# A change to a kernel

A Trainium2 kernel in raw Bass. Each change is traced through the code before it is run; then its result is given, and at the end why.

## The inputs

From the reference program:

~~~python
D_MODEL = 1024
BATCH = 1
SEQ = 256
DEPTH = 2
GRID_W = 64
N_HEADS = 16
N_KV_HEADS = 4
HEAD_DIM = D_MODEL // N_HEADS
GROUP = N_HEADS // N_KV_HEADS
Q_BLOCK = 128
ROPE_THETA = 10000.0
ATTN_QKV = N_HEADS * HEAD_DIM + 2 * N_KV_HEADS * HEAD_DIM
GLA_HEADS = 4
GLA_DK = D_MODEL // 2 // GLA_HEADS
GLA_DV = D_MODEL // GLA_HEADS
GLA_QK = GLA_HEADS * GLA_DK
GLA_V = GLA_HEADS * GLA_DV
GATE_RANK = 16
GATE_TAU = 16.0
GLA_CHUNK = 64
GLA_IN = 2 * GLA_QK + 2 * GLA_V + 2 * GATE_RANK
D_FF = 4 * D_MODEL
N_MIXERS = 2
N_ATTN = (DEPTH + 1) // 2
N_GLA = DEPTH // 2
EPS = 1e-6
N_ATTN_HEADS = 8
ATTN_HEAD_DIM = 64
ATTN_WIDTH = N_ATTN_HEADS * ATTN_HEAD_DIM
MOBA_BLOCK = 256
MOBA_TOPK = 3
Q_CHUNK = 16
CONV_WIDTH = 512
CONV_K = 3
N_BRANCH = 2
SPLIT_SIZES = (ATTN_WIDTH, ATTN_WIDTH, ATTN_WIDTH, CONV_WIDTH, CONV_WIDTH, CONV_WIDTH, D_MODEL, D_MODEL)
IN_COLS = sum(SPLIT_SIZES)
SPLIT_POINTS = tuple(int(s) for s in np.cumsum(SPLIT_SIZES)[:-1])
PEER_HEADS = 8
def setup_inputs(seed=0):
    out = dict(first_inputs(seed))
    for name, value in second_inputs(seed + 1).items():
        if name != "x":
            out[name + "_2"] = value
    return out
def setup_inputs(seed=0):
    import zlib
    import numpy as np
    out = dict(_drawn_inputs(seed))
    spreads = {}
    factors = {'attn_q_norm': 3.731, 'attn_k_norm': 3.43, 'norm2_g_2': 2.878, 'final_g_2': 2.91}
    for name, (base, spread) in spreads.items():
        noise = np.random.default_rng([zlib.crc32(name.encode()), seed]).standard_normal(out[name].shape)
        drawn = base * np.exp(spread * noise) if base else spread * noise
        out[name] = __import__('jax').numpy.asarray(drawn.astype(out[name].dtype))
    for name, factor in factors.items():
        out[name] = (out[name] * factor).astype(out[name].dtype)
    return out
~~~

## The kernel

This version passes the check below. Parts that the changes do not touch are left out, as marked.

~~~python
import math
from contextlib import ExitStack, contextmanager
import numpy as np
import concourse.bass as bass
from concourse import mybir
ALU = mybir.AluOpType
ACT = mybir.ActivationFunctionType
AX = mybir.AxisListType
F32 = mybir.dt.float32
F32R = mybir.dt.float32r
U32 = mybir.dt.uint32
P = 128
D = 1024
S = 256
T = S // P
KC = D // P
HALF = 512
EPS = 1e-6
SLOTS = 4
PANEL = 4096
PIECE = PANEL // 4
# ... lines 22 to 39 left out
    def __init__(self, eng, sem):
        self.eng, self.sem, self.n = eng, sem, 0
# ... lines 42 to 61 left out
    def turn(self):
        assert self.n == 0, "clear it ahead of the loop"
        yield
        self.clear()
class Stage:
    def __init__(self, nc, K, mem, name):
        K.stages += 1
        self.nc, self.K, self.mem, self.name, self.used = nc, K, mem, f"{name}{K.stages}", 0
    def sb(self, name, shape, dt=F32):
        return self.mem.enter_context(self.nc.sbuf_tensor(f"{self.name}_{name}", shape, dt))
    def ps(self, name, shape, dt=F32):
        return self.mem.enter_context(self.nc.psum_tensor(f"{self.name}_{name}", shape, dt))
    def sem(self, name):
        self.used += 1
        return self.mem.enter_context(self.nc.semaphore(f"{self.name}_{name}", num=STAGE_SEMS + self.used - 1))
    def pool_sem(self, name):
        self.K.pool_sems += 1
        return self.mem.enter_context(self.nc.semaphore(f"{self.name}_{name}",
# ... lines 80 to 83 left out
def stage(nc, K, name):
    with ExitStack() as mem:
        st = Stage(nc, K, mem, name)
        yield st
        nc.all_engine_barrier(sems_to_clear=range(STAGE_SEMS, STAGE_SEMS + st.used))
def columns(w, n):
    return w[:, n * HALF:(n + 1) * HALF].rearrange("(k p) n -> p k n", p=P)
def ring_view(K, slot, k=KC):
    return K.ring[:, slot, :].rearrange("p (k n) -> p k n", k=k)
def begin_ring(nc, K):
    K.loaded = K.used = 0
    nc.all_engine_barrier(sems_to_clear=range(K.ring_in[0].num, K.ada_out.num + 1))
def start_panels(dma, K, panels, split_done=None, first=None):
    for src, k in panels:
        before = K.loaded - SLOTS
# ... lines 99 to 105 left out
    first = K.used
# ... lines 107 to 110 left out
class Parts:
    def __init__(self, mem, nc, name, shape):
        self.hi, self.lo = (mem.enter_context(nc.sbuf_tensor(f"{name}_{n}", shape, F32R)) for n in ("hi", "lo"))
def rest_of(dve, out_lo, a, hi):
    return dve.tensor_tensor(out_lo, a, hi.bitcast(F32), ALU.subtract)
def three_passes(pe, out, lhs, rhs, at, to, start, stop, **more):
    pe.matmul(out, at(lhs.hi), to(rhs.hi), start=start, stop=False, **more)
    pe.matmul(out, at(lhs.hi), to(rhs.lo), start=False, stop=False, **more)
    return pe.matmul(out, at(lhs.lo), to(rhs.hi), start=False, stop=stop, **more)
def setup(nc, K, A, first_panels):
    with stage(nc, K, "setup") as st:
        root = st.sb("root", [P, 1])
        loaded, made, gpsimd_own = map(st.sem, ("loaded", "made", "gpsimd_own"))
        with nc.Block(no_gpsimd_drain=True) as block:
            @block.sync
            def _(sp):
                sp.dma_start(K.x[:], A.x[0].rearrange("(t p) d -> p t d", p=P)).then_inc(loaded, 16)
                start_panels(sp, K, first_panels)
                sp.wait_ge(loaded, 16)
            @block.gpsimd
            def _(pool):
                own = Chain(pool, gpsimd_own)
                own(pool.memset(K.ident[:], 0.0))
                pool.affine_select(out=K.ident[:], in_=K.ident[:], compare_op=ALU.not_equal, fill=1.0,
                                   base=0, pattern=[[-1, P]], channel_multiplier=1).then_inc(made, 1)
            @block.scalar
            def _(act):
                act.wait_ge(made, 1)
                act.activation(root[:], K.ident[:, 0:1], ACT.Sqrt)
def row_of(K, layer, n):
    return K.ada_dram[layer, n:n + 1, :].partition_broadcast(P)
# ... lines 142 to 152 stand in the diff
        squared, ms_done, std_done, scaled, xn_done, turned, hi_done, loaded, stored, dve_own = map(
            st.sem, ("squared", "ms_done", "std_done", "scaled", "xn_done", "turned", "hi_done", "loaded",
                     "stored", "dve_own"))
        def bank(n):
            return tp[:, n, :].rearrange("p (k n) -> p k n", k=4)
        with nc.Block(no_gpsimd_drain=True) as block:
# ... lines 159 to 177 left out
            def _(dve):
                own = Chain(dve, dve_own)
                own(dve.tensor_tensor_reduce(squares[:, 0, :], K.x[:, 0, :], K.x[:, 0, :], 1.0, 0.0,
                                             ALU.mult, ALU.add, ssq[:, 0:1]))
                dve.wait_ge(squared, 1)
                dve.tensor_scalar(ms[:], ssq[:], 1.0 / D, EPS, ALU.mult, ALU.add).then_inc(ms_done, 1)
                dve.wait_ge(std_done, 1)
# ... lines 185 to 192 stand in the diff
                            out=xn[:, t, f:f + HALF], in0=K.x[:, t, f:f + HALF], scalar=rstd[:, t:t + 1],
                            in1=rows[:, f:f + HALF], op0=ALU.mult,
                            op1=ALU.mult).then_inc(xn_done if plain else scaled, 1)
                    for f in () if plain else (0, HALF):
                        dve.wait_ge(scaled, 2 * t + f // HALF + 1)
                        dve.tensor_tensor(xn[:, t, f:f + HALF], xn[:, t, f:f + HALF], K.mod[:, 1, f:f + HALF],
                                          ALU.add).then_inc(xn_done, 1)
                for n in range(2 * T if hT else 0):
                    dve.wait_ge(hi_done, n + 1)
                    rest_of(dve, halves(hT.lo, n), bank(n), halves(hT.hi, n))
            @block.tensor
            def _(pe):
                for n in range(2 * T if hT else 0):
                    t, h = n // 2, n % 2
                    pe.wait_ge(xn_done, n + 1)
                    for k in range(4):
# ... lines 209 to 279 stand in the diff
    if piece >= PIECES:
        act.wait_ge(piece_free, piece - PIECES + 1)
    act.activation(w.hi[:, piece % PIECES, :], K.ring[:, i % SLOTS, c * PIECE:(c + 1) * PIECE],
                   ACT.Copy).then_inc(hi_done, 1)
def chunk_of(K, i, m):
    return ring_view(K, i % SLOTS)[:, :, m * P:(m + 1) * P]
def rest_of_piece(dve, K, w, i, c, piece, hi_done, split_done):
# ... lines 287 to 297 stand in the diff
    assert K.loaded == panels[0] + SLOTS
    K.loaded = panels[0] + 2 * PAIRS
    layer, c, rows_ada, bias = conditions
    ROWS = ADA // P
    STEPS = 2
    LOADS = ROWS // STEPS
    EACH = ROWS // TURNS
# ... lines 305 to 311 stand in the diff
        c_row = st.sb("c_row", [P, D])
        ada_bias = st.sb("ada_bias", [P, ROWS])
        turn_sums = st.sb("turn_sums", [P, EACH])
        ada_in = [st.pool_sem(f"ada_in{n}") for n in range(2)]
        (hid_full, relu_done, act2_done, in_hi, in_split, out_hi, out_split, hidden_hi, hidden_split, act_used,
# ... lines 317 to 322 stand in the diff
            return w_out[bass.ds(n * HALF, HALF), :].rearrange("(k p) n -> p k n", p=P)
        def raw_in(g, m):
            return ring_view(K, slot_in[g])[:, :, m * P:(m + 1) * P]
        def raw_out(g, m):
            return ring_view(K, slot_out[g], 4)[:, m, :]
        def by_row(a):
            return a.rearrange("p (k n) -> p k n", k=KC)
        with nc.Block() as block:
# ... lines 331 to 353 left out
            def _(pool):
                def load(n, slot):
# ... lines 356 to 359 left out
                with pool.Fori(1, LOADS // 2) as j:
                    for slot in range(2):
                        pool.wait_ge(summed, STEPS * (2 * j + (slot - 1)))
                        load(j, slot)
            @block.tensor
            def _(pe):
                for t in range(T):
# ... lines 367 to 480 stand in the diff
        self.ssq = st.sb("tail_ssq", [P, T, 2])
        self.ms, self.std, self.rstd = (st.sb(f"tail_{n}", [P, T]) for n in ("ms", "std", "rstd"))
        self.root_of_one = st.sb("tail_root_of_one", [P, 1])
        (self.summed, self.added, self.squared, self.ms_done, self.std_done, self.xn_done, self.turned, self.hi_done,
         self.rows_in) = map(st.sem, ("tail_summed", "tail_added", "tail_squared", "tail_ms_done", "tail_std_done",
                                      "tail_xn_done", "tail_turned", "tail_hi_done", "tail_rows_in"))
    def sync(self, sp, gain):
        sp.dma_start(self.rows, gain.partition_broadcast(P)).then_inc(self.rows_in, 16)
    def last_pieces(self, pe, lhs, w, first, split_done, bank_ready):
        buffers = w.hi.shape[1]
# ... lines 491 to 513 left out
    def scalar(self, act):
        def square(t, h):
            act.wait_ge(self.added, 2 * t + h + 1)
            f = h * HALF
            act.activation(self.squares[:, t, f:f + HALF], self.K.x[:, t, f:f + HALF], ACT.Square,
                           accum_out=self.ssq[:, t, h:h + 1]).then_inc(self.squared, 1)
        def root(t):
            act.wait_ge(self.ms_done, t + 1)
            act.activation(self.std[:, t:t + 1], self.ms[:, t:t + 1], ACT.Sqrt).then_inc(self.std_done, 1)
        def high(n):
            act.wait_ge(self.turned, n + 1)
            act.activation(halves(self.hT.hi, n), self.bank(n).rearrange("p (k n) -> p k n", k=4),
                           ACT.Copy).then_inc(self.hi_done, 1)
# ... lines 527 to 542 left out
        def mean(t):
            dve.wait_ge(self.squared, 2 * t + 2)
            own(dve.tensor_scalar(self.ms[:, t:t + 1], self.ssq[:, t, 0:1], self.ssq[:, t, 1:2], 1.0 / D, ALU.add,
                                  ALU.mult))
            dve.tensor_scalar(self.ms[:, t:t + 1], self.ms[:, t:t + 1], EPS, None, ALU.add).then_inc(self.ms_done, 1)
# ... lines 548 to 556 left out
        def low(n):
            dve.wait_ge(self.hi_done, n + 1)
            rest_of(dve, halves(self.hT.lo, n), self.bank(n).rearrange("p (k n) -> p k n", k=4),
                    halves(self.hT.hi, n))
# ... lines 561 to 574 left out
def gla(nc, K, A, memory, csum, gain, own_panels, out_panels, following):
    KINDS = ("k", "q", "v", "v", "gate", "gate")
    PANELS = len(KINDS)
    PIECES_IN = 4 * PANELS
    ALL = PIECES_IN + 8
    BUFFERS = 4
    hT, shared, keysT = memory.hT, memory.shared, memory.keysT
    panels = take_panels(K, PANELS + 2)
# ... lines 583 to 593 left out
        ssq, ms, std, rstd = (st.sb(n, [P, GLA_H, T]) for n in ("ssq", "ms", "std", "rstd"))
        sums = st.ps("sums", [P, 2, T, HALF])
        more = st.ps("more", [P, 4, HALF])
# ... lines 597 to 600 left out
            def first(name, shape):
                return early.enter_context(nc.sbuf_tensor(f"{st.name}_{name}", shape, F32))
# ... lines 603 to 622 left out
        def turn(n):
            return more[:, (2, 3, 0, 1)[n], :]
# ... lines 625 to 633 left out
            st.sem, ("hi_done", "split_done", "piece_used", "bank_free", "made", "decayed", "summed", "exped",
                     "ke_done", "kd_done", "qe_done", "turned", "moved"))
# ... lines 636 to 644 left out
        with nc.Block(no_gpsimd_drain=True) as block:
# ... lines 646 to 667 left out
                def keep(a, where, base, mult, step, op):
                    own(pool.affine_select(out=a, in_=a, compare_op=op, fill=0.0, base=base,
                                           pattern=[[step, where]], channel_multiplier=mult))
# ... lines 671 to 887 left out
                def high(half):
                    for t in range(T):
                        n = 2 * half + t
                        act.wait_ge(out_turned, n + 1)
                        act.activation(oT.hi[:, 4 * half:4 * half + 4, t * P:(t + 1) * P],
                                       more[:, n, :].rearrange("p (k n) -> p k n", k=4), ACT.Copy).then_inc(out_hi, 1)
# ... lines 894 to 1041 left out
    PANELS, PIECES_IN, ALL, BUFFERS = 3, 12, 20, 4
    PAIRS = N_HEADS // 2
    GROUPS = ((0, 8), (1, N_KV), (0, 8))
    hT, shared, keysT = memory.hT, memory.shared, memory.keysT
    panels = take_panels(K, PANELS + 2)
    scale = HD ** -0.5
# ... lines 1048 to 1050 left out
        rows = st.sb("rows", [P, D])
# ... lines 1052 to 1054 left out
        squares, xs, crossed = (st.sb(n, [P, T, HALF]) for n in ("squares", "xs", "crossed"))
# ... lines 1056 to 1059 left out
        ms, std, rstd = (st.sb(n, [P, 3, T, 8]) for n in ("ms", "std", "rstd"))
        top, shift, total, inverse = (st.sb(n, [P, 4 * PAIRS]) for n in ("top", "shift", "total", "inverse"))
        sums = st.ps("sums", [P, 2, T, HALF])
        more = st.ps("more", [P, 4, HALF])
# ... lines 1064 to 1071 left out
            st.sem, ("hi_done", "split_done", "piece_used", "small_in", "squared", "ms_done", "std_done", "taken",
                     "v_moved", "rotated", "turned_in", "moved_in"))
        (scored, shift_done, exp_done, normed, turned, moved, pv_done, o_hi, o_moved, dve_own) = map(
            st.sem, ("scored", "shift_done", "exp_done", "normed", "turned", "moved", "pv_done", "o_hi", "o_moved",
                     "dve_own"))
# ... lines 1077 to 1092 left out
        def turn(h):
            return more[:, 2 + h % 2, :].rearrange("p (k n) -> p k n", k=T)
# ... lines 1095 to 1100 left out
        with nc.Block(no_gpsimd_drain=True) as block:
# ... lines 1102 to 1113 left out
            def _(pool):
                side.gpsimd(pool)
# ... lines 1116 to 1228 left out
                def root(g):
                    act.wait_ge(ms_done, g + 1)
                    heads = GROUPS[g][1]
                    act.activation(std[:, g, :, 0:heads], ms[:, g, :, 0:heads], ACT.Sqrt).then_inc(std_done, 1)
# ... lines 1233 to 1255 left out
                def high(pair):
                    act.wait_ge(pv_done, pair + 1)
                    act.activation(hT.hi[:, pair, :], o_of(pair), ACT.Copy).then_inc(o_hi, 1)
# ... lines 1259 to 1398 left out
def block_one(nc, K, A, memory):
    gains = A.norm_mix, A.norm_mlp
    def gain(kind, layer):
# ... lines 1402 to 1412 left out
    hT = memory.hT
    begin_ring(nc, K)
    setup(nc, K, A, [])
    norm(nc, K, gain(0, 0), hT=hT, panels=wide(w_qkv, (0, 2)))
    attention(nc, K, A, memory, gain(1, 0), own_panels=wide(w_qkv, (1,)),
# ... lines 1418 to 1424 stand in the diff
    mlp(nc, K, hT, A.mlp_w_in[1], A.mlp_w_out[1], conditions(1), following=wide(A.w_in_2[0], range(SLOTS)),
        rows=[(memory.shared[:, 0, :], A.final_norm.rearrange("(a n) -> a n", a=1).partition_broadcast(P)),
              (memory.shared[:, 1, :], row_of(K, 0, SCALE1)),
# ... lines 1428 to 1434 stand in the diff
        self.whole = st.sb("whole", [P, 3 * P], mybir.dt.int32)
        self.few = st.sb("few", [P, TOPK], mybir.dt.int32)
        self.own_sem = st.sem("tables_own")
    def gpsimd(self, pool):
        own = Chain(pool, self.own_sem)
# ... lines 1440 to 1448 left out
def mix(nc, K, A, l, hT, shared, keysT, first_panels, own_panels, following):
    kinds = ["q", "k", "v", "b", "c", "h", 0, 1, 2, 3]
    PANELS = len(kinds)
    panels = take_panels(K, PANELS + 2)
    FIRST, EVERY = 9, 3
    BUFFERS = 4
    scale = HD ** -0.5
    sub_keys = A.keys_turned[l]
    with stage(nc, K, "mix") as st:
        turned = {n: st.sb(n, [P, 4, S]) for n in ("q", "k", "b", "c", "h")}
# ... lines 1459 to 1463 left out
        top, shift, total, inverse = (st.sb(n, [P, 2 * MH]) for n in ("top", "shift", "total", "inverse"))
        conv_cols = st.sb("conv_cols", [P, CONV_K, 4])
        part = st.sb("part", [P, 4, S])
# ... lines 1467 to 1469 left out
        yc.hi, yc.lo = hT.hi[:, 0:4, :], hT.lo[:, 0:4, :]
        sums = st.ps("sums", [P, 2, 2, HALF])
        scores = st.ps("scores", [P, 2, HALF])
        rest = st.ps("rest", [P, 2, HALF])
        turn, o = rest[:, 0, 0:3 * P], rest[:, 1, 0:S]
# ... lines 1475 to 1477 left out
            st.sem, ("hi_done", "split_done", "piece_used", "bank_free", "small_in",
                     "conv_done", "conv_hi", "conv_lo", "pool_own"))
# ... lines 1480 to 1490 left out
        with nc.Block(no_gpsimd_drain=True) as block:
# ... lines 1492 to 1743 left out
def experts(nc, K, A, l, hT, scores, shared, keysT, following=(), out=None):
# ... lines 1745 to 1749 left out
    rows = A.experts_uv.rearrange("l e a d -> (l e) (a d)")
    SINGLES = range(ALL - 3 * GROUP, ALL)
    out_panels, panels = take_panels(K, 2), take_panels(K, SLOTS)
# ... lines 1753 to 1761 left out
        xn = st.sb("xn", [P, T, D])
# ... lines 1763 to 1769 left out
        sums, left = (st.sb(n, [P, 2, TOPK * TOPK]) for n in ("sums", "left"))
# ... lines 1771 to 1778 left out
        shift, total, inverse = (st.sb(n, [P, UNITS]) for n in ("shift", "total", "inverse"))
        ssq, base, std, rstd = (st.sb(n, [P, 2 * T]) for n in ("ssq", "base", "std", "rstd"))
        last_ssq, last_ms, last_std, last_rstd = (st.sb(f"last_{n}", [P, 2 * T]) for n in ("ssq", "ms", "std", "rstd"))
# ... lines 1782 to 1784 left out
        factor2, scaled = xn[:, 0, :], xn[:, 1, :]
        last_x = xn[:, 1, :]
        added, gained = (h2T[:, 4 * n:4 * n + 4, :].rearrange("p k n -> p (k n)") for n in range(2))
# ... lines 1788 to 1803 left out
        first = st.ps("first", [P, 2, HALF])
        second = st.ps("second", [P, 2, HALF])
# ... lines 1806 to 1808 left out
        turn = (third, second)
# ... lines 1810 to 1835 left out
        squares = third[:].rearrange("p b n -> p (b n)")
# ... lines 1837 to 2191 left out
                def square(t, n):
                    act.wait_ge(x_done, 2 * t + n + 1)
                    own(act.activation(made[t][:, n, :], K.x[:, t, n * HALF:(n + 1) * HALF], ACT.Square,
                                       accum_out=ssq[:, 2 * t + n:2 * t + n + 1]))
                    act.sem_inc(sq_done, 1)
# ... lines 2197 to 2440 left out
    def __init__(self, nc, kept):
        self.keysT = kept.enter_context(nc.sbuf_tensor("keysT", [P, 2 * PH, P], F32))
        self.shared = kept.enter_context(nc.sbuf_tensor("shared", [P, 2, D], F32))
        where = nc.sbuf_base
        self.hT = Parts(kept, nc, "mix_hT", [P, KC, S])
        self.scores = nc.alloc_sbuf_tensor_at("scores", [P, T, PH, 2 * NKEYS], F32, offset=where)
# ... lines 2447 to 2452 left out
        keysT, hT, scores, shared = memory.keysT, memory.hT, memory.scores, memory.shared
        mix(nc, K, A, l, hT, shared, keysT, first_panels=wide(w_in, range(2, SLOTS)) if l else (),
            own_panels=wide(w_in, range(SLOTS, 10)),
            following=[(w, 4) for w in proj] + wide(w_out, range(2)) + wide(w_query, range(2)))
# ... lines 2457 to 2461 left out
    K = Kept()
    K.stages = K.pool_sems = 0
    K.ada_dram = nc.dram_tensor("ada_rows", (LAYERS, 6, D), F32, kind="Internal").ap()
    with ExitStack() as kept:
        def sb(name, shape, dt=F32):
            return kept.enter_context(nc.sbuf_tensor(name, shape, dt))
        K.ring = sb("ring", [P, SLOTS, PANEL])
        K.x = sb("x", [P, T, D])
        K.mod = sb("mod", [P, 2, D])
        K.ident = sb("ident", [P, P])
        K.ada = sb("ada", [P, LAYERS, ADA // P])
        K.far = sb("far", [P, 3 * P])
        K.places = sb("places", [P, TOPK])
        K.ring_in = [kept.enter_context(nc.semaphore(f"ring_in{n}")) for n in range(SLOTS)]
        K.keys_in = kept.enter_context(nc.semaphore("keys_in"))
        K.mod_in = kept.enter_context(nc.semaphore("mod_in"))
        K.ada_out = kept.enter_context(nc.semaphore("ada_out"))
        K.rows_in = kept.enter_context(nc.semaphore("rows_in"))
        memory = Memory(nc, kept)
# ... lines 2481 to 2500 left out
    A = Kept()
# ... lines 2502 to 2507 left out
    turned = _np.asarray(inputs["sub_keys_2"]).reshape(LAYERS, 2 * PH, NKEYS, P).transpose(0, 3, 1, 2)
# ... lines 2509 to 2519 left out
~~~

## The check

Each version is built for the chip and then run in the instruction-level simulator with its race detector on. The run must end, and the outputs must be finite and agree with the reference within bounds. A version can fail by a data race, a semaphore race, a deadlock, NaN or inf, wrong values, a read of memory that it has not written, or a refusal by the build. The simulator fills memory that was never written with NaN and refuses most reads of bytes that still belong to an earlier tile.

## Change 1, to the kernel above

~~~diff
--- before.py
+++ after.py
@@ -142,11 +142,11 @@
 def halves(a, n):
     t, h = n // 2, n % 2
     return a[:, 4 * h:4 * h + 4, t * P:(t + 1) * P]
-def norm(nc, K, gain=None, hT=None, out=None, panels=(), there=None):
+def norm(nc, K, gain=None, hT=None, out=None, panels=()):
     with stage(nc, K, "norm") as st:
         xn = st.sb("xn", [P, T, D])
-        plain = gain is not None or there is not None
-        rows = st.sb("rows", [P, D]) if gain is not None else there if there is not None else K.mod[:, 0, :]
+        plain = gain is not None
+        rows = st.sb("rows", [P, D]) if gain is not None else K.mod[:, 0, :]
         ssq, ms, std, rstd = (st.sb(n, [P, T]) for n in ("ssq", "ms", "std", "rstd"))
         tp = st.ps("tp", [P, 2 * T, HALF])
         squares = tp[:].rearrange("p (t b) n -> p t (b n)", t=T)
@@ -185,8 +185,6 @@
                 own(dve.reciprocal(rstd[:], std[:]))
                 if gain is not None:
                     dve.wait_ge(loaded, 16)
-                if there is not None:
-                    dve.wait_ge(K.rows_in, 16)
                 for t in range(T):
                     for f in (0, HALF):
                         dve.scalar_tensor_tensor(
@@ -209,71 +207,6 @@
                         f = (4 * h + k) * P
                         mm = pe.transpose(tp[:, n, k * P:(k + 1) * P], xn[:, t, f:f + P], K.ident[:])
                     mm.then_inc(turned, 1)
-def between_blocks(nc, K, A, memory):
-    hT, rows = memory.hT, memory.shared[:, 0, :]
-    with stage(nc, K, "bridge") as st:
-        xn = st.sb("xn", [P, T, D])
-        ssq, ms, std, rstd = (st.sb(n, [P, 2, T]) for n in ("ssq", "ms", "std", "rstd"))
-        tp = st.ps("tp", [P, 2 * T, HALF])
-        squares = tp[:].rearrange("p (t b) n -> p t (b n)", t=T)
-        (squared, ms_done, std_done, x_done, scaled, xn_done, turned, hi_done, dve_own) = map(
-            st.sem, ("squared", "ms_done", "std_done", "x_done", "scaled", "xn_done", "turned", "hi_done", "dve_own"))
-        def bank(n):
-            return tp[:, n, :].rearrange("p (k n) -> p k n", k=4)
-        with nc.Block(no_gpsimd_drain=True) as block:
-            @block.scalar
-            def _(act):
-                act.activation(squares[:, 1, :], K.x[:, 1, :], ACT.Square,
-                               accum_out=ssq[:, 0, 1:2]).then_inc(squared, 1)
-                act.wait_ge(ms_done, 1)
-                act.activation(std[:, 0, :], ms[:, 0, :], ACT.Sqrt).then_inc(std_done, 1)
-                for t in range(T):
-                    act.wait_ge(x_done, t + 1)
-                    act.activation(squares[:, t, :], K.x[:, t, :], ACT.Square,
-                                   accum_out=ssq[:, 1, t:t + 1]).then_inc(squared, 1)
-                act.wait_ge(ms_done, 2)
-                act.activation(std[:, 1, :], ms[:, 1, :], ACT.Sqrt).then_inc(std_done, 1)
-                for n in range(2 * T):
-                    act.wait_ge(turned, n + 1)
-                    act.activation(halves(hT.hi, n), bank(n), ACT.Copy).then_inc(hi_done, 1)
-            @block.vector
-            def _(dve):
-                own = Chain(dve, dve_own)
-                own(dve.tensor_tensor_reduce(squares[:, 0, :], K.x[:, 0, :], K.x[:, 0, :], 1.0, 0.0,
-                                             ALU.mult, ALU.add, ssq[:, 0, 0:1]))
-                dve.wait_ge(squared, 1)
-                dve.tensor_scalar(ms[:, 0, :], ssq[:, 0, :], 1.0 / D, EPS, ALU.mult, ALU.add).then_inc(ms_done, 1)
-                dve.wait_ge(std_done, 1)
-                own(dve.reciprocal(rstd[:, 0, :], std[:, 0, :]))
-                for t in range(T):
-                    dve.scalar_tensor_tensor(out=K.x[:, t, :], in0=K.x[:, t, :], scalar=rstd[:, 0, t:t + 1],
-                                             in1=rows, op0=ALU.mult, op1=ALU.mult).then_inc(x_done, 1)
-                dve.wait_ge(squared, 3)
-                dve.tensor_scalar(ms[:, 1, :], ssq[:, 1, :], 1.0 / D, EPS, ALU.mult, ALU.add).then_inc(ms_done, 1)
-                dve.wait_ge(std_done, 2)
-                own(dve.reciprocal(rstd[:, 1, :], std[:, 1, :]))
-                dve.wait_ge(x_done, T)
-                for t in range(T):
-                    for f in (0, HALF):
-                        dve.scalar_tensor_tensor(
-                            out=xn[:, t, f:f + HALF], in0=K.x[:, t, f:f + HALF], scalar=rstd[:, 1, t:t + 1],
-                            in1=K.mod[:, 0, f:f + HALF], op0=ALU.mult, op1=ALU.mult).then_inc(scaled, 1)
-                    for f in (0, HALF):
-                        dve.wait_ge(scaled, 2 * t + f // HALF + 1)
-                        dve.tensor_tensor(xn[:, t, f:f + HALF], xn[:, t, f:f + HALF], K.mod[:, 1, f:f + HALF],
-                                          ALU.add).then_inc(xn_done, 1)
-                for n in range(2 * T):
-                    dve.wait_ge(hi_done, n + 1)
-                    rest_of(dve, halves(hT.lo, n), bank(n), halves(hT.hi, n))
-            @block.tensor
-            def _(pe):
-                for n in range(2 * T):
-                    t, h = n // 2, n % 2
-                    pe.wait_ge(xn_done, n + 1)
-                    for k in range(4):
-                        f = (4 * h + k) * P
-                        mm = pe.transpose(tp[:, n, k * P:(k + 1) * P], xn[:, t, f:f + P], K.ident[:])
-                    mm.then_inc(turned, 1)
 def split_piece(act, K, w, i, c, piece, piece_free, hi_done):
     if c == 0:
         act.wait_ge(K.ring_in[i % SLOTS], arrived(i))
@@ -287,11 +220,168 @@
     dve.wait_ge(hi_done, piece + 1)
     rest_of(dve, w.lo[:, piece % PIECES, :], K.ring[:, i % SLOTS, c * PIECE:(c + 1) * PIECE],
             w.hi[:, piece % PIECES, :]).then_inc(split_done, 1)
+class Ending:
+    def __init__(self, st, K, acc, hid, hT, row, again):
+        self.K, self.acc, self.hid, self.hT, self.row, self.again = K, acc, hid, hT, row, again
+        self.more = st.ps("more", [P, 2, HALF])
+        self.xn = st.sb("xn", [P, T, D])
+        self.ssq = st.sb("ssq", [P, 2, T, 2])
+        self.ms, self.std, self.rstd = (st.sb(n, [P, 2, T]) for n in ("ms", "std", "rstd"))
+        self.whole = st.sb("whole", [P, 2, T])
+        (self.summed, self.squared, self.weighed, self.squared2, self.ms_done, self.std_done, self.rstd_done,
+         self.scaled, self.xn_done, self.turned, self.hi_done) = map(
+            st.sem, ("end_summed", "end_squared", "end_weighed", "end_squared2", "end_ms_done", "end_std_done",
+                     "end_rstd_done", "end_scaled", "end_xn_done", "end_turned", "end_hi_done"))
+    def sums(self, t, f=0, n=D):
+        return self.acc[:, t, :, :].rearrange("p b n -> p (b n)")[:, f:f + n]
+    def bank(self, n):
+        return (self.hid, self.more)[n // 2][:, n % 2, :]
+    def transposes(self, pe, t):
+        for h in range(2):
+            pe.wait_ge(self.xn_done, 2 * t + h + 1)
+            for k in range(4):
+                f = (4 * h + k) * P
+                mm = pe.transpose(self.bank(2 * t + h)[:, k * P:(k + 1) * P], self.xn[:, t, f:f + P], self.K.ident[:])
+            mm.then_inc(self.turned, 1)
+    def scalar(self, act):
+        def square(t, f, n, part):
+            act.wait_ge(self.summed, 1 if t == 0 else 2 + part)
+            act.activation(self.xn[:, t, f:f + n], self.sums(t, f, n), ACT.Square,
+                           accum_out=self.ssq[:, 0, t, part:part + 1]).then_inc(self.squared, 1)
+        def square_weighed(t, f, n, part, ready):
+            act.wait_ge(self.weighed, ready)
+            act.activation(self.xn[:, t, f:f + n], self.K.x[:, t, f:f + n], ACT.Square,
+                           accum_out=self.ssq[:, 1, t, part:part + 1]).then_inc(self.squared2, 1)
+        def root(t, r, n):
+            act.wait_ge(self.ms_done, n)
+            act.activation(self.std[:, r, t:t + 1], self.ms[:, r, t:t + 1], ACT.Sqrt).then_inc(self.std_done, 1)
+        def high(n):
+            act.wait_ge(self.turned, n + 1)
+            act.activation(halves(self.hT.hi, n), self.bank(n).rearrange("p (k n) -> p k n", k=4),
+                           ACT.Copy).then_inc(self.hi_done, 1)
+        def normalise(t):
+            act.wait_ge(self.rstd_done, t + 1)
+            act.wait_ge(self.scaled, 2 * t + 2)
+            act.activation(self.K.x[:, t, :], self.K.x[:, t, :], ACT.Copy, scale=self.rstd[:, 0, t:t + 1])
+        square(0, 0, D, 0)
+        if self.again:
+            square_weighed(0, 0, D, 0, 2)
+            root(0, 0, 1)
+            root(0, 1, 2)
+            square(1, 0, HALF, 0)
+            square_weighed(1, 0, HALF, 0, 3)
+            normalise(0)
+            square(1, HALF, HALF, 1)
+            square_weighed(1, HALF, HALF, 1, 4)
+            root(1, 0, 3)
+            high(0)
+            root(1, 1, 4)
+            high(1)
+            normalise(1)
+        else:
+            root(0, 0, 1)
+            act.activation(self.K.x[:, 0, :], self.sums(0), ACT.Copy)
+            square(1, 0, HALF, 0)
+            high(0)
+            high(1)
+            square(1, HALF, HALF, 1)
+            root(1, 0, 2)
+        high(2)
+        high(3)
+    def vector(self, dve, own):
+        def weigh(t, f, part):
+            dve.wait_ge(self.summed, 1 if t == 0 else 2 + part)
+            dve.tensor_tensor(self.K.x[:, t, f:f + HALF], self.sums(t, f, HALF), self.row[:, f:f + HALF],
+                              ALU.mult).then_inc(self.weighed, 1)
+        def total(r, t, parts):
+            if parts == 1:
+                return self.ssq[:, r, t, 0:1]
+            own(dve.tensor_tensor(self.whole[:, r, t:t + 1], self.ssq[:, r, t, 0:1], self.ssq[:, r, t, 1:2], ALU.add))
+            return self.whole[:, r, t:t + 1]
+        def mean(t, parts, squares):
+            dve.wait_ge(self.squared, squares)
+            dve.tensor_scalar(self.ms[:, 0, t:t + 1], total(0, t, parts), 1.0 / D, EPS, ALU.mult,
+                              ALU.add).then_inc(self.ms_done, 1)
+        def inverse(t, r, n):
+            dve.wait_ge(self.std_done, n)
+            own(dve.reciprocal(self.rstd[:, r, t:t + 1], self.std[:, r, t:t + 1]))
+        def mean_again(t, parts, squares):
+            dve.wait_ge(self.squared2, squares)
+            r = self.rstd[:, 0, t:t + 1]
+            own(dve.tensor_scalar(self.whole[:, 1, t:t + 1], total(1, t, parts), r, r, ALU.mult, ALU.mult))
+            dve.tensor_scalar(self.ms[:, 1, t:t + 1], self.whole[:, 1, t:t + 1], 1.0 / D, EPS, ALU.mult,
+                              ALU.add).then_inc(self.ms_done, 1)
+        def scaled(t, f):
+            dve.scalar_tensor_tensor(out=self.xn[:, t, f:f + HALF], in0=self.sums(t, f, HALF),
+                                     scalar=self.rstd[:, 0, t:t + 1], in1=self.row[:, f:f + HALF], op0=ALU.mult,
+                                     op1=ALU.mult).then_inc(self.xn_done, 1)
+        def both(t):
+            dve.tensor_tensor(self.whole[:, 0, t:t + 1], self.rstd[:, 0, t:t + 1], self.rstd[:, 1, t:t + 1],
+                              ALU.mult).then_inc(self.rstd_done, 1)
+            dve.wait_ge(self.rstd_done, t + 1)
+        def scaled_again(t, f):
+            dve.scalar_tensor_tensor(out=self.xn[:, t, f:f + HALF], in0=self.K.x[:, t, f:f + HALF],
+                                     scalar=self.whole[:, 0, t:t + 1], in1=self.K.mod[:, 0, f:f + HALF], op0=ALU.mult,
+                                     op1=ALU.mult).then_inc(self.scaled, 1)
+        def shifted(t, f):
+            dve.wait_ge(self.scaled, 2 * t + f // HALF + 1)
+            dve.tensor_tensor(self.xn[:, t, f:f + HALF], self.xn[:, t, f:f + HALF], self.K.mod[:, 1, f:f + HALF],
+                              ALU.add).then_inc(self.xn_done, 1)
+        def copied(part):
+            dve.wait_ge(self.summed, 2 + part)
+            f = part * HALF
+            dve.tensor_copy(self.K.x[:, 1, f:f + HALF], self.sums(1, f, HALF))
+        def low(n):
+            dve.wait_ge(self.hi_done, n + 1)
+            rest_of(dve, halves(self.hT.lo, n), self.bank(n).rearrange("p (k n) -> p k n", k=4),
+                    halves(self.hT.hi, n))
+        if self.again:
+            weigh(0, 0, 0)
+            weigh(0, HALF, 0)
+            mean(0, 1, 1)
+            inverse(0, 0, 1)
+            mean_again(0, 1, 1)
+            inverse(0, 1, 2)
+            both(0)
+            scaled_again(0, 0)
+            weigh(1, 0, 0)
+            scaled_again(0, HALF)
+            weigh(1, HALF, 1)
+            mean(1, 2, 3)
+            shifted(0, 0)
+            inverse(1, 0, 3)
+            mean_again(1, 2, 3)
+            shifted(0, HALF)
+            inverse(1, 1, 4)
+            both(1)
+            scaled_again(1, 0)
+            scaled_again(1, HALF)
+            shifted(1, 0)
+            shifted(1, HALF)
+            low(0)
+            low(1)
+        else:
+            mean(0, 1, 1)
+            inverse(0, 0, 1)
+            scaled(0, 0)
+            scaled(0, HALF)
+            copied(0)
+            low(0)
+            low(1)
+            copied(1)
+            mean(1, 2, 3)
+            inverse(1, 0, 2)
+            scaled(1, 0)
+            scaled(1, HALF)
+        low(2)
+        low(3)
 def mlp(nc, K, hT, w_in, w_out, conditions, following=(), rows=(), scale=None):
     PAIRS = D_FF // HALF
     TURNS = PAIRS // 2
     CH = 8
     LAG = 2
+    BUFFERS = 4
+    HELD = CH - BUFFERS
     panels = take_panels(K, 2 * PAIRS)
     slot_in, slot_out = ([(panels[0] + 2 * g + o) % SLOTS for g in range(2)] for o in range(2))
     at_in, at_out = ([arrived(panels[0] + 2 * g + o) for g in range(2)] for o in range(2))
@@ -305,7 +395,8 @@
     with stage(nc, K, "mlp") as st:
         acc = st.ps("acc", [P, T, 2, HALF])
         hid = st.ps("hid", [P, 2, HALF])
-        first_w, second_w = (Parts(st.mem, nc, f"{st.name}_{n}", [P, 2, PIECE]) for n in ("in", "out"))
+        first_w, second_w = (Parts(st.mem, nc, f"{st.name}_{n}", [P, buffers, PIECE])
+                             for n, buffers in (("in", 2), ("out", BUFFERS)))
         relu, act2 = (st.sb(n, [P, 2, S]) for n in ("relu", "act2"))
         hidden = Parts(st.mem, nc, f"{st.name}_hidden", [P, 4, S])
         ada_rows = st.sb("ada_rows", [P, 2, STEPS, D])
@@ -317,6 +408,7 @@
          summed, c_in, kept_sums, added, dve_own) = map(
             st.sem, ("hid_full", "relu_done", "act2_done", "in_hi", "in_split", "out_hi", "out_split", "hidden_hi",
                      "hidden_split", "act_used", "summed", "c_in", "kept_sums", "added", "dve_own"))
+        ending = Ending(st, K, acc, hid, hT, rows[0][0], scale is not None)
         def src_in(n):
             return w_in.rearrange("(k p) n -> p k n", p=P)[:, :, bass.ds(n * HALF, HALF)]
         def src_out(n):
@@ -367,114 +459,142 @@
                     for b in range(2):
                         pe.matmul(acc[:, t, b, :], K.ident[:], K.x[:, t, b * HALF:(b + 1) * HALF],
                                   start=True, stop=False, skip_group_check=True)
-                pe.sem_inc(act_used, LAG)
-                with pe.Fori(0, TURNS) as i:
-                    def first(c):
-                        if c >= 2:
-                            pe.wait_ge(relu_done, i * CH + c - 1)
-                        pe.wait_ge(in_split, i * CH + c + 1)
-                        for k in range(KC):
-                            mm = three_passes(pe, hid[:, c % 2, 0:S], first_w, hT,
-                                              lambda x: x[:, c % 2, k * P:(k + 1) * P], lambda x: x[:, k, :],
-                                              start=k == 0, stop=k == KC - 1)
-                        mm.then_inc(hid_full, 1)
-                    def second(c):
-                        pe.wait_ge(hidden_split, i * CH + c + 1)
-                        pe.wait_ge(out_split, i * CH + c + 1)
-                        for t in range(T):
-                            for b in range(2):
-                                mm = three_passes(pe, acc[:, t, b, :], hidden, second_w,
-                                                  lambda x: x[:, c % 4, t * P:(t + 1) * P],
-                                                  lambda x: x[:, c % 2, b * HALF:(b + 1) * HALF],
-                                                  start=False, stop=False, skip_group_check=True)
-                        mm.then_inc(act_used, 1)
+                pe.sem_inc(act_used, BUFFERS)
+                def first(i, c):
+                    if c >= 2:
+                        pe.wait_ge(relu_done, i * CH + c - 1)
+                    pe.wait_ge(in_split, i * CH + c + 1)
+                    for k in range(KC):
+                        mm = three_passes(pe, hid[:, c % 2, 0:S], first_w, hT,
+                                          lambda x: x[:, c % 2, k * P:(k + 1) * P], lambda x: x[:, k, :],
+                                          start=k == 0, stop=k == KC - 1)
+                    mm.then_inc(hid_full, 1)
+                def second(i, c, parts):
+                    pe.wait_ge(hidden_split, i * CH + c + 1)
+                    pe.wait_ge(out_split, i * CH + c + 1)
+                    for t, b in parts:
+                        mm = three_passes(pe, acc[:, t, b, :], hidden, second_w,
+                                          lambda x: x[:, c % 4, t * P:(t + 1) * P],
+                                          lambda x: x[:, c % BUFFERS, b * HALF:(b + 1) * HALF],
+                                          start=False, stop=False, skip_group_check=True)
+                    return mm
+                every = [(t, b) for t in range(T) for b in range(2)]
+                with pe.Fori(0, TURNS - 1) as i:
                     for c in range(CH + LAG):
                         if c < CH:
-                            first(c)
+                            first(i, c)
                         if c >= LAG:
-                            second(c - LAG)
+                            second(i, c - LAG, every).then_inc(act_used, 1)
+                last = TURNS - 1
+                for c in range(CH):
+                    first(last, c)
+                    if LAG <= c < HELD + LAG:
+                        second(last, c - LAG, every).then_inc(act_used, 1)
+                for c in range(HELD, CH):
+                    mm = second(last, c, every[0:2])
+                mm.then_inc(ending.summed, 1)
+                for c in range(HELD, CH):
+                    mm = second(last, c, every[2:3])
+                mm.then_inc(ending.summed, 1)
+                pe.wait_ge(relu_done, CH * TURNS)
+                for c in range(HELD, CH):
+                    mm = second(last, c, every[3:4])
+                    if c == CH - 2 and scale is None:
+                        ending.transposes(pe, 0)
+                mm.then_inc(ending.summed, 1)
+                if scale is not None:
+                    ending.transposes(pe, 0)
+                ending.transposes(pe, 1)
             @block.scalar
             def _(act):
-                with act.Fori(0, TURNS) as i:
-                    def first(c):
-                        g, m = c // 4, c % 4
-                        if m == 0:
-                            act.wait_ge(K.ring_in[slot_in[g]], 16 * i + at_in[g])
-                        if c >= 2:
-                            act.wait_ge(hid_full, i * CH + c - 1)
-                        act.activation(by_row(first_w.hi[:, c % 2, :]), raw_in(g, m),
-                                       ACT.Copy).then_inc(in_hi, 1)
-                    def rectify(c):
-                        act.wait_ge(hid_full, i * CH + c + 1)
-                        act.activation(relu[:, c % 2, :], hid[:, c % 2, 0:S], ACT.Relu).then_inc(relu_done, 1)
-                    def second(c):
-                        g, m = c // 4, c % 4
-                        if m == 0:
-                            act.wait_ge(K.ring_in[slot_out[g]], 16 * i + at_out[g])
-                        act.wait_ge(act_used, i * CH + (c + 1 - 2 + LAG))
-                        act.activation(second_w.hi[:, c % 2, :], raw_out(g, m), ACT.Copy).then_inc(out_hi, 1)
-                        act.wait_ge(act2_done, i * CH + c + 1)
-                        act.activation(hidden.hi[:, c % 4, :], act2[:, c % 2, :],
-                                       ACT.Copy).then_inc(hidden_hi, 1)
+                def first(i, c):
+                    g, m = c // 4, c % 4
+                    if m == 0:
+                        act.wait_ge(K.ring_in[slot_in[g]], 16 * i + at_in[g])
+                    if c >= 2:
+                        act.wait_ge(hid_full, i * CH + c - 1)
+                    act.activation(by_row(first_w.hi[:, c % 2, :]), raw_in(g, m),
+                                   ACT.Copy).then_inc(in_hi, 1)
+                def rectify(i, c):
+                    act.wait_ge(hid_full, i * CH + c + 1)
+                    act.activation(relu[:, c % 2, :], hid[:, c % 2, 0:S], ACT.Relu).then_inc(relu_done, 1)
+                def second(i, c):
+                    g, m = c // 4, c % 4
+                    if m == 0:
+                        act.wait_ge(K.ring_in[slot_out[g]], 16 * i + at_out[g])
+                    act.wait_ge(act_used, i * CH + c + 1)
+                    act.activation(second_w.hi[:, c % BUFFERS, :], raw_out(g, m), ACT.Copy).then_inc(out_hi, 1)
+                    act.wait_ge(act2_done, i * CH + c + 1)
+                    act.activation(hidden.hi[:, c % 4, :], act2[:, c % 2, :],
+                                   ACT.Copy).then_inc(hidden_hi, 1)
+                def turn(i):
                     for c in range(CH + LAG):
                         if c >= LAG:
-                            rectify(c - LAG)
+                            rectify(i, c - LAG)
                         if c < CH:
-                            first(c)
+                            first(i, c)
                         if c >= LAG:
-                            second(c - LAG)
-                act.wait_ge(act_used, CH * TURNS + LAG)
-                act.activation(K.x[:, 1, :], acc[:, 1, :, :].rearrange("p b n -> p (b n)"), ACT.Copy)
+                            second(i, c - LAG)
+                with act.Fori(0, TURNS - 1) as i:
+                    turn(i)
+                turn(TURNS - 1)
+                ending.scalar(act)
             @block.vector
             def _(dve):
                 own = Chain(dve, dve_own)
                 dve.wait_ge(c_in, 16 * 2)
-                with dve.Fori(0, TURNS) as i:
-                    def first(c):
-                        dve.wait_ge(in_hi, i * CH + c + 1)
-                        rest_of(dve, by_row(first_w.lo[:, c % 2, :]), raw_in(c // 4, c % 4),
-                                by_row(first_w.hi[:, c % 2, :])).then_inc(in_split, 1)
-                    def square(c):
-                        dve.wait_ge(relu_done, i * CH + c + 1)
-                        a = relu[:, c % 2, :]
-                        dve.tensor_tensor(act2[:, c % 2, :], a, a, ALU.mult).then_inc(act2_done, 1)
-                    def second(c):
-                        dve.wait_ge(out_hi, i * CH + c + 1)
-                        rest_of(dve, second_w.lo[:, c % 2, :], raw_out(c // 4, c % 4),
-                                second_w.hi[:, c % 2, :]).then_inc(out_split, 1)
-                        dve.wait_ge(hidden_hi, i * CH + c + 1)
-                        rest_of(dve, hidden.lo[:, c % 4, :], act2[:, c % 2, :],
-                                hidden.hi[:, c % 4, :]).then_inc(hidden_split, 1)
-                    def condition(step):
-                        load, k = divmod(step, STEPS)
-                        slot = load % 2
-                        if k == 0:
-                            dve.wait_ge(ada_in[slot], 16 * EACH // STEPS // 2 * i + 16 * (load // 2 + 1))
-                        a = ada_rows[:, slot, k, :]
-                        dve.tensor_tensor_reduce(a, a, c_row[:], 1.0, 0.0, ALU.mult, ALU.add,
-                                                 turn_sums[:, step:step + 1]).then_inc(summed, 1)
-                    for c in range(CH + LAG):
-                        if c >= LAG:
-                            square(c - LAG)
-                        step = 3 * (c - 1) // 2
-                        if 0 < c <= CH:
-                            condition(step)
-                        if c < CH:
-                            first(c)
-                        if c >= LAG:
-                            second(c - LAG)
-                        if 0 < c <= CH and c % 2 == 0:
-                            condition(step + 1)
+                def first(i, c):
+                    dve.wait_ge(in_hi, i * CH + c + 1)
+                    rest_of(dve, by_row(first_w.lo[:, c % 2, :]), raw_in(c // 4, c % 4),
+                            by_row(first_w.hi[:, c % 2, :])).then_inc(in_split, 1)
+                def square(i, c):
+                    dve.wait_ge(relu_done, i * CH + c + 1)
+                    a = relu[:, c % 2, :]
+                    dve.tensor_tensor(act2[:, c % 2, :], a, a, ALU.mult).then_inc(act2_done, 1)
+                def second(i, c):
+                    dve.wait_ge(out_hi, i * CH + c + 1)
+                    rest_of(dve, second_w.lo[:, c % BUFFERS, :], raw_out(c // 4, c % 4),
+                            second_w.hi[:, c % BUFFERS, :]).then_inc(out_split, 1)
+                    dve.wait_ge(hidden_hi, i * CH + c + 1)
+                    rest_of(dve, hidden.lo[:, c % 4, :], act2[:, c % 2, :],
+                            hidden.hi[:, c % 4, :]).then_inc(hidden_split, 1)
+                def condition(i, step):
+                    load, k = divmod(step, STEPS)
+                    slot = load % 2
+                    if k == 0:
+                        dve.wait_ge(ada_in[slot], 16 * EACH // STEPS // 2 * i + 16 * (load // 2 + 1))
+                    a = ada_rows[:, slot, k, :]
+                    dve.tensor_tensor_reduce(a, a, c_row[:], 1.0, 0.0, ALU.mult, ALU.add,
+                                             turn_sums[:, step:step + 1]).then_inc(summed, 1)
+                def keep(i):
                     dve.wait_ge(summed, EACH * i + EACH)
                     dve.tensor_copy(K.ada[:, layer, bass.ds(EACH * i, EACH)], turn_sums[:]).then_inc(kept_sums, 1)
                     dve.wait_ge(kept_sums, i + 1)
-                dve.tensor_tensor(K.ada[:, layer, :], K.ada[:, layer, :], ada_bias[:], ALU.add).then_inc(added, 1)
+                def turn(i):
+                    for c in range(CH + LAG):
+                        if c >= LAG:
+                            square(i, c - LAG)
+                        step = 3 * (c - 1) // 2
+                        if 0 < c <= CH:
+                            condition(i, step)
+                        if c < CH:
+                            first(i, c)
+                        if c >= LAG:
+                            second(i, c - LAG)
+                        if 0 < c <= CH and c % 2 == 0:
+                            condition(i, step + 1)
+                with dve.Fori(0, TURNS - 1) as i:
+                    turn(i)
+                    keep(i)
+                dve.wait_ge(K.rows_in, 16 * len(rows))
                 if scale is not None:
                     dve.wait_ge(K.rows_in, 16 * (1 + len(rows)))
                     own(dve.scalar_tensor_tensor(out=K.mod[:, 0, :], in0=scale, scalar=1.0, in1=K.mod[:, 0, :],
                                                  op0=ALU.add, op1=ALU.mult))
-                dve.wait_ge(act_used, CH * TURNS + LAG)
-                own(dve.tensor_copy(K.x[:, 0, :], acc[:, 0, :, :].rearrange("p b n -> p (b n)")))
+                turn(TURNS - 1)
+                keep(TURNS - 1)
+                dve.tensor_tensor(K.ada[:, layer, :], K.ada[:, layer, :], ada_bias[:], ALU.add).then_inc(added, 1)
+                ending.vector(dve, own)
 class Tail:
     def __init__(self, st, K, sums, bank, xn, squares, rows, hT):
         self.K, self.sums, self.bank, self.xn, self.squares, self.rows, self.hT = K, sums, bank, xn, squares, rows, hT
@@ -1418,7 +1538,6 @@
               out_panels=wide(w_o, range(2)), following=pairs(0, range(2)))
     mlp(nc, K, hT, A.mlp_w_in[0], A.mlp_w_out[0], conditions(0), following=wide(w_gla, (1, 0, 2, 3)),
         rows=[(memory.shared[:, 0, :], gain(0, 1).partition_broadcast(P))])
-    norm(nc, K, hT=hT, there=memory.shared[:, 0, :])
     with nc.sbuf_tensor("csum0", [P, ADA], F32) as csum:
         gla(nc, K, A, memory, csum, gain(1, 1), own_panels=wide(w_gla, (4, 5)),
             out_panels=wide(A.gla_w_o[0], range(2)), following=pairs(1, range(2)))
@@ -1428,7 +1547,6 @@
               (K.mod[:, 0, :], A.norm1_g_2[0:1, :].partition_broadcast(P)),
               (K.mod[:, 1, :], row_of(K, 0, SHIFT1))],
         scale=memory.shared[:, 1, :])
-    between_blocks(nc, K, A, memory)
 class Tables:
     def __init__(self, st, K):
         self.K = K
~~~

### Trace

1. Hunks in order.
- `norm` loses `there` and its `K.rows_in` wait; `between_blocks` goes.
- `Ending` is new: PSUM `more` (2 banks), SBUF `xn`, `ssq`, `ms`, `std`, `rstd`, `whole`, and eleven semaphores.
- `mlp` gets `BUFFERS = 4`, `HELD = 4` and four buffers in `second_w`.
- PE, ACT and DVE loop `TURNS - 1` times and peel the last turn. PE then finishes `acc` in three parts and transposes.
- DVE gains `dve.wait_ge(K.rows_in, 16 * len(rows))` and applies `scale` before the last turn.
- `block_one` drops the `norm` and `between_blocks` calls.

2. Space. PSUM: `acc` 4 banks, `hid` 2, `more` 2, so all 8 and no more.
SBUF per partition, kept: ring 65536, x 8192, mod 8192, ident 512, ada 384, far 1536, places about 64, keysT 8192, shared 8192, hT 16384, giving 117184.
The stage: `first_w` 16384, `second_w` 32768, relu and act2 4096, hidden 8192, `ada_rows` 16384, `c_row` 4096, bias and sums 240, xn 8192, small about 96, giving 90448.
The sum is 207632 against about 208 KiB, so about 5 KiB remains. Some kept allocations may stand in omitted lines.

3. Buffer reuse. PE does `pe.sem_inc(act_used, BUFFERS)`, and ACT waits `i * CH + c + 1`. At i=0, c=0..3 the 4 suffices. At c=4 it needs 5, so `second(0)` is finished, which frees slot 0 of both `second_w` and `hidden`.
A middle trip, i=3, c=2: 27 is needed, so 23 seconds are done, the last being global chunk 22; global chunk 26 reuses its slot. Right.

4. Last turn, i=7. Seconds 0..3 increment `act_used` up to 4+56+4=64. ACT's last need is 56+8=64. PE issues `first(7)` after `second(3)`, and it needs `relu_done` 62, which is rectify of c=5. ACT reaches that at its step 7 after `second(4)`, which needs `act_used` 61, already given by `second(0)`. No cycle. Chunks 4..7 keep four separate slots in both buffers until the held passes end.

5. Partial sums. `every[0:2]` is t=0 with both banks, then (1,0), then (1,1). `summed` is 1, 2, 3 with each bank complete. All four held chunks are added once to each bank, and `start=False` preserves the sum. Transposes go to `hid` and `more`, other banks than `acc`.

6. Do transposes overwrite live `hid`? `pe.wait_ge(relu_done, CH * TURNS)` is 64, all rectifies. ACT's `high` writes `hT.hi` only after `turned`, behind the last `first` on PE, whose matmuls complete in program order. DVE's `low` waits `hi_done`.

7. First mlp (`scale is None`). DVE: mean(0) at `squared` 1, inverse at `std_done` 1, two `scaled` giving `xn_done` 2. PE at c=6 waits for those; neither needs `summed` 3. ACT then takes square(1,0) at `summed` 2, high(0), high(1), and square(1,HALF) at 3. DVE: copied(0), low(0), low(1), copied(1), mean(1) at `squared` 3, inverse at `std_done` 2. The totals agree and no cycle appears. `K.x` is copied unnormalised, which is what the removed `norm` left.

8. Second mlp (`again`). `weighed` 1..4 goes to `square_weighed` with ready 2, 3, 4. `ms_done` order is (0,r0), (0,r1), (1,r0), (1,r1), matched by roots 1..4 and inverses 1..4. ACT's normalise(0) needs `rstd_done` 1 and `scaled` 2; DVE gives both before `mean(1, 2, 3)`, which needs ACT's later square. ACT's high(0) needs shifted(0,0), which stands before inverse(1,0,3) on DVE; root(1,0,3) stands before high(0) on ACT. high(1) needs shifted(0,HALF), which precedes inverse(1,1,4), whose root precedes high(1). No cycle.

9. Algebra. K.x is sums·row. The second mean is Σ(K.x²)·r·r/D + EPS, the mean square of the normalised row. xn is K.x·(rstd0·rstd1)·mod0 + mod1, and `normalise` makes K.x the block output. This equals the removed stage.

10. `xn` as scratch: ACT squares write it, and DVE writes it only after `squared` or `squared2`. ACT's two squares overwrite each other, and nobody reads the discarded values, though no wait orders the two writes. `whole[:, 0, 1]` is summed, read by mean, then rewritten by `both`, all on DVE with a wait before its reader.

11. Do ACT and DVE meet in one PSUM bank? In the again branch, `square(0, 0, D, 0)` and `weigh(0, 0, 0)` both wait for `summed` 1 and read acc banks of t=0. In the other branch ACT's `Copy` of `sums(0)` can meet `scaled(0, 0)`. The Trainium skill's PSUM page says that reads against reads collide on silicon. Nothing orders these pairs. Both are reads, so no bytes depend on the order; whether the simulator's detector counts a read pair is not shown. This stays open as a B risk.

12. `K.rows_in`. The first mlp has one row: wait 16. The later constant `16 * (1 + len(rows))` shows the count is carried over. The second mlp shows four rows, so it waits 64 and then 80. If the four row DMAs were still in flight from 16 at that wait, 64 could be met by differing shares, but DVE uses nothing before the 80 wait. Values are safe; a strict semaphore check might object. The issue of those DMAs is in omitted lines, as is whether they wait for the last turn, which would now matter for the earlier wait.

13. Operands. DVE `scalar_tensor_tensor` takes one PSUM input and one SBUF input; `weigh` does likewise. `rest_of` has one PSUM input. ACT `Copy` with a [P,1] scale uses an allowed pointer operand. `K.mod[:, 0, :]` is scaled under `own` before the ending reads it.

14. Weighing. Counts, slots, algebra and space close. The riskiest new access is the unordered ACT and DVE reading of `acc[:, 0]`. Both readers are closed against the writer by `mm.then_inc(ending.summed, 1)`, yet not against each other. Next is the intermediate `rows_in` wait, followed by the full one. A pass is the likelier forecast, with B and C as the residual risks.

Verdict before the run: it passes the check (chance of passing: 60 in 100).

### Result

The version failed with a data race.

~~~text
PsumBankConflict: PSUM bank conflict (core 0): DVE READ(mlp4_acc) and the earlier Activation READ(mlp4_acc) both use PSUM bank 0, partitions 0-31, and nothing orders them: the earlier instruction is Activation instruction #234 and engine DVE is only synchronized with Activation instructions through #233.
Prior Instruction I-2128 : ACT Activation out=[dt.float32@x_set:[[2048, 128], [1, 1024]]] in=[dt.float32@mlp4_acc_set:[[2048, 128], [1, 1024]], 0, 1, 0] func=ActivationFunctionType.Copy 
Current Instruction I-2366 : DVE TensorScalarPtr wait:S[mlp4_dve_own]>=1 out=[dt.float32@mlp4_xn_set:[[2048, 128], [1, 512]]] in=[dt.float32@mlp4_acc_set:[[2048, 128], [1, 512]], dt.float32@mlp4_rstd_set:[[4, 128], [1, 1]], dt.float32@shared_set:[[2048, 128], [1, 512]]] op0=AluOpType.mult reverse0=False op1=AluOpType.mult reverse1=False apply_transpose=False is_tensor_scalar_addr=False is_scalar_tensor_tensor=True is_tensor_tensor_scan=False negate_second_output=False  update:S[mlp4_end_xn_done]++1
~~~

## Trying a fix

Step 11 named this pair: Activation #234, the Copy of `sums(0)`, against DVE's `scaled(0, 0)` on bank 0 of `mlp4_acc`. The repair orders it and the same slip in `copied` and `weigh`; step 12's partial `rows_in` wait goes too.

~~~diff
--- before.py
+++ after.py
@@ -281,4 +281,5 @@
         else:
             root(0, 0, 1)
+            act.wait_ge(self.xn_done, 2)
             act.activation(self.K.x[:, 0, :], self.sums(0), ACT.Copy)
             square(1, 0, HALF, 0)
@@ -291,5 +292,5 @@
     def vector(self, dve, own):
         def weigh(t, f, part):
-            dve.wait_ge(self.summed, 1 if t == 0 else 2 + part)
+            dve.wait_ge(self.squared, 1 if t == 0 else 2 + part)
             dve.tensor_tensor(self.K.x[:, t, f:f + HALF], self.sums(t, f, HALF), self.row[:, f:f + HALF],
                               ALU.mult).then_inc(self.weighed, 1)
@@ -329,5 +330,5 @@
                               ALU.add).then_inc(self.xn_done, 1)
         def copied(part):
-            dve.wait_ge(self.summed, 2 + part)
+            dve.wait_ge(self.squared, 2 + part)
             f = part * HALF
             dve.tensor_copy(self.K.x[:, 1, f:f + HALF], self.sums(1, f, HALF))
@@ -587,5 +588,6 @@
                     turn(i)
                     keep(i)
-                dve.wait_ge(K.rows_in, 16 * len(rows))
+                if scale is None:
+                    dve.wait_ge(K.rows_in, 16 * len(rows))
                 if scale is not None:
                     dve.wait_ge(K.rows_in, 16 * (1 + len(rows)))
~~~

The Copy follows both `scaled` reads by `xn_done` 2. `weigh` and `copied` follow the square of the same bank by `squared` 1, 2, 3, which also implies `summed`. `weigh(1, HALF, 1)` needs `squared` 3 behind `normalise(0)`, whose `scaled` 2 comes earlier on DVE, so no cycle appears. The second mlp waits only for 80 rows. Residual risks are a fault in unprinted users of `rows_in` and the space total; a pass is likely. Chance of passing: 85 in 100.

The patched version passed the check.

The run confirms that the message is gone and the check passes; the patched version was not run on a chip. The `xn_done`, `copied` and `weigh` waits cure the pairs by ordering ScalarE and VectorE on each bank, and give up their overlap there. No hunk was run alone, so a fault in the earlier `rows_in` wait is unproven. "The second mlp waits only for 80 rows" is false: it waits for the count 80, from five row loads.

## Why change 1 failed

The rule comes from the Trainium skill's PSUM page: two engines may not use one bank and 32-partition quadrant at once, reads included. Before the change ACT copied `acc[:, 1, :, :]` and DVE `acc[:, 0, :, :]`, so their banks never met. A chip would be harmed if the accesses overlap: the page measured ScalarE and VectorE reads of one bank ending in status 1004, mostly with wrong data.

The trace in hindsight. Step 11 found the exact pair and left it as an open risk, played down with "Both are reads, so no bytes depend on the order". The PSUM page it cited denies that: colliding readers mostly get wrong data. The absence of an order was certain too: `std_done` comes from the root, and the copy follows it with no wait on DVE. Step 14 then closed the readers against PE's `summed` only and forecast a pass. The `weigh` and `square` pair named in step 11 was equally unordered, and the patched version orders it; `copied` against `square(1, ...)` was never named.

Step 4 is also wrong. `PAIRS = D_FF // HALF` is 8, so `TURNS` is 4 and the last turn is i=3, not 7; the final `act_used` and `relu_done` are 32, not 64, the `relu_done` need of the last `first` is 30, not 62, and the `act_used` need of ACT's `second(4)` is 29, not 61. Step 6 repeats the 64, and step 3's "middle trip" i=3 is the last. The conclusions on slots survive the correction.

To carry over. When a change lets two of TensorE, ScalarE and VectorE access one PSUM bank in the same 32-partition quadrant, reads included, list every such pair and demand that semaphore waits order the two, directly or through other instructions. A shared wait on the TensorE writer orders neither reader against the other.
